# A change to a kernel

A Trainium2 kernel in raw Bass. Each change is traced through the code before it is run; then its result is given, and at the end why.

## The inputs

From the reference program:

~~~python
D_MODEL = 1024
BATCH = 1
SEQ = 256
DEPTH = 2
HEAD_DIM = 64
NSA_HEADS = 8
NSA_GROUPS = 2
NSA_HPG = NSA_HEADS // NSA_GROUPS
CMP_LEN = 32
CMP_STRIDE = 16
CMP_HIDDEN = 256
SEL_BLK = 64
N_SEL = 16
WINDOW = 512
DSA_HEADS = 8
DSA_KV_RANK = 128
IDX_HEADS = 8
IDX_DIM = 64
DSA_TOPK = 256
DIFF_HEADS = 8
DIFF_DIM = 64
D_FF = 4 * D_MODEL
NUM_BUCKETS = 32
MAX_DISTANCE = 128
REL_HEADS = NSA_HEADS + DSA_HEADS
QBLK = 128
N_EVEN = (DEPTH + 1) // 2
N_ODD = DEPTH // 2
ALPHA = (2 * DEPTH) ** 0.25
BETA = (8 * DEPTH) ** -0.25
NEG_INF = -1e30
BIG = 1e9
EPS = 1e-5
NSA_Q = NSA_HEADS * HEAD_DIM
NSA_KV = 2 * NSA_GROUPS * HEAD_DIM
NSA_GATE = NSA_HEADS * 3
DSA_Q = DSA_HEADS * HEAD_DIM
EVEN_SIZES = (NSA_Q, NSA_KV, NSA_KV, NSA_KV, NSA_GATE, DSA_Q, DSA_KV_RANK, IDX_HEADS * IDX_DIM, IDX_DIM, IDX_HEADS)
EVEN_IN = sum(EVEN_SIZES)
EVEN_OUT = NSA_Q + DSA_HEADS * HEAD_DIM
ODD_IN = 3 * DIFF_HEADS * 2 * DIFF_DIM
ODD_OUT = DIFF_HEADS * 2 * DIFF_DIM
DEPTH_2 = 1
CONV_W = 5
def setup_inputs(seed=0):
    out = dict(first_inputs(seed))
    for name, value in second_inputs(seed + 1).items():
        if name != "x":
            out[name + "_2"] = value
    return out
def setup_inputs(seed=0):
    import zlib
    import numpy as np
    out = dict(_drawn_inputs(seed))
    spreads = {}
    factors = {'nsa_pe_k': 19.988,
     'dsa_kv_norm': 8.0,
     'diff_subln': 8.0,
     'dn_out_norm_2': 11.687,
     'q_norm_2': 27.356,
     'k_norm_2': 27.284,
     'norm_mix_post_2': 3.6,
     'norm_mlp_pre_2': 13.642,
     'norm_mlp_post_2': 51.804}
    for name, (base, spread) in spreads.items():
        noise = np.random.default_rng([zlib.crc32(name.encode()), seed]).standard_normal(out[name].shape)
        drawn = base * np.exp(spread * noise) if base else spread * noise
        out[name] = __import__('jax').numpy.asarray(drawn.astype(out[name].dtype))
    for name, factor in factors.items():
        out[name] = (out[name] * factor).astype(out[name].dtype)
    return out
~~~

## The kernel

This version passes the check below. Parts that the changes do not touch are left out, as marked.

~~~python
import math
from contextlib import ExitStack
from functools import partial
import numpy as np
import concourse.bass as bass
from concourse import mybir
F32 = mybir.dt.float32
F32R = mybir.dt.float32r
ALU = mybir.AluOpType
ACT = mybir.ActivationFunctionType
AX_X = mybir.AxisListType.X
ROOTS = "natural_log_exp_and_others"
P = 128
D = 1024
KT = D // P
SEQ = 256
QT = SEQ // P
DFF = 4 * D
# ... lines 19 to 27 left out
CMP_LEN, CMP_STRIDE = 32, 16
# ... lines 29 to 31 left out
HALF = 64
# ... lines 33 to 37 left out
KW = SLOT // D
N_UP = DFF // CW
LAG = 2
US = 4
LEVELS = 7
JOIN = LEVELS - 1
# ... lines 44 to 57 left out
    at = np.where(dist >= 0, t5_bucket(dist), NUM_BUCKETS)
    return np.ascontiguousarray(rows[at].transpose(0, 2, 1))
def square_masks():
# ... lines 61 to 63 left out
    j = i // HALF * HALF + np.arange(HALF)[None, :]
    for back in (0, 1):
        for level in range(JOIN):
# ... lines 67 to 82 left out
for _name, _n in COLUMNS:
    COL_AT[_name] = (sum(n for _, n in COLUMNS[:len(COL_AT)]), _n)
N_COLS = sum(n for _, n in COLUMNS)
# ... lines 86 to 88 left out
        np.eye(P, dtype=np.float32), turn(inputs["c"]), turn(inputs["ada_b"]), turn(inputs["ln_g"]),
# ... lines 90 to 92 left out
class Signal:
    def __init__(self, nc, ctx, engine):
        self.nc, self.ctx, self.engine = nc, ctx, engine
# ... lines 96 to 98 left out
        self.counts, self.on = {}, None
    def stage(self, name):
        if name not in self.sems:
            self.sems[name] = self.ctx.enter_context(self.nc.semaphore(f"{self.engine}_{name}"))
        self.on = name
# ... lines 104 to 127 left out
    def at(self, name, times=1):
# ... lines 129 to 136 left out
    def take(self, e, name, signal, *told, hold=False):
        i = self.free.pop(0)
        if self.emptied[i] is not None:
            of, what = self.emptied[i]
            e.wait_ge(*of.at(*what))
        self.emptied[i] = (signal, told)
        self.by_name[name] = i
        if not hold:
            self.free.append(i)
        return self.t[i]
# ... lines 147 to 158 left out
        self.at, self.top = 0, 0
    def take(self, name, *shape, rows=P, dtype=F32, at=None):
        n = int(np.prod(shape))
        if at is None:
            at, self.at = self.at, self.at + -(-n // 8) * 8
        assert self.base + 4 * (at + n) <= self.end, (name, at, n, (self.end - self.base) // 4)
        self.top = max(self.top, at + n)
        t = self.nc.alloc_sbuf_tensor_at(name, [P, n], dtype, offset=self.base + 4 * at)
        a = t[0:rows, :]
        if len(shape) == 2:
            return a.rearrange("p (a b) -> p a b", a=shape[0])
        if len(shape) == 3:
            return a.rearrange("p (a b c) -> p a b c", a=shape[0], b=shape[1])
        return a
# ... lines 173 to 187 left out
WEIGHTS = [
# ... lines 189 to 191 left out
    *[c_ for i in range(4) for c_ in cols_of("od_w_in", 0, i * CW, D + i * CW, 2 * D + i * CW)],
# ... lines 193 to 200 left out
WIDTH = {"nsa_w2_k": HALF, "nsa_w2_v": HALF, "nsa_w1_k": 256, "nsa_w1_v": 256}
def piece_shape(piece):
    name, _, kind, *at_n = piece
    return (P, KT, sum(at_n[1::2])) if kind == "cols" else (P, at_n[1], WIDTH.get(name, D))
def raw_name(key):
    return "raw_" + (key if isinstance(key, str) else "_".join(str(k) for k in key))
# ... lines 207 to 213 left out
        at, n = at_n
        w = w[:, at * n:at * n + n, :]
    return np.ascontiguousarray(w).reshape(P, -1)
def program(nc, I, out):
    ctx = ExitStack()
    with ctx:
        mem = Memory(nc)
# ... lines 221 to 240 left out
        x_tok = mem.take("x_tok", QT, D)
# ... lines 242 to 257 left out
        n_tok = mem.take("n_tok", QT, D)
        y_tmp = mem.take("y_tmp", QT, D)
# ... lines 260 to 262 left out
        ln_rows = mem.take("ln_rows", 2, D)
        gate_rows = mem.take("gate_rows", 2, D)
# ... lines 265 to 289 left out
        v_cmp = mem.take("v_cmp", 2, HALF)
# ... lines 291 to 304 left out
        w2 = mem.take("w2", 2, 2, HALF, at=spare_at + 3568)
        ik_tok = mem.take("ik_tok", QT, HALF, at=spare_at + 3824)
# ... lines 307 to 315 left out
        late_at = phase_base + 160
        LATE = 9
        all_masks = mem.take("masks", 6 * P + (2 * JOIN + 1) * HALF, at=late_at)
        masks = all_masks[:, 0:6 * P].rearrange("p (a b) -> p a b", a=6)
        half_masks = all_masks[:, 6 * P:].rearrange("p (a b) -> p a b", a=2 * JOIN + 1)
        after = late_at + (6 + 2 * LEVELS) * P
        a_log_row, dtb_row = mem.take("a_log_row", 8, at=after), mem.take("dtb_row", 8, at=after + 8)
        qk_norm_row = mem.take("qk_norm_row", 2, 64, at=after + 16)
        rope = mem.take("rope", 3, 64, at=after + 144)
        meta_x = mem.take("meta_x", D, rows=META, at=after + 336)
# ... lines 326 to 328 left out
        IN2 = MLP1 + 2 * N_UP
        OUT2 = IN2 + 11
        MLP2 = OUT2 + 4
        assert len(WEIGHTS) == MLP2 + 2 * N_UP
        PLACE, BEFORE = [], []
        for c in range(len(WEIGHTS)):
            may = range(2 if c < MLP0 or IN2 + 9 <= c < MLP2 else 3)
# ... lines 336 to 348 left out
        LOADS = [
# ... lines 350 to 353 left out
            *mlp_loads(MLP0, {2 + 2 * i: a for i, a in enumerate(
# ... lines 355 to 357 left out
            *w(IN2, IN2 + 1, IN2 + 2), *raw_("ba"), *w(*range(IN2 + 3, OUT2 + 4)), *w(*range(MLP2, MLP2 + 2 * N_UP))]
# ... lines 359 to 361 left out
        BY_SELF = {("ada", 0, 4 + i // 2, i % 2): (name, LAND_OF[:i].count(name) + 1) for i, name in enumerate(LAND_OF)}
        LAND_BEFORE = {item: [o for o in BY_SELF if BY_SELF[o] == (name, nth - 1)] for item, (name, nth) in BY_SELF.items()}
        LOAD_AT = {item: k for k, item in enumerate(LOADS)}
        RING = [item for item in LOADS if item not in BY_SELF]
        RING_AT = {item: k for k, item in enumerate(RING)}
# ... lines 367 to 390 left out
        def low_made(c):
            return vec.at("low", c)
        def ring_free(item):
            if item[0] == "w":
                return low_made(item[1])
# ... lines 396 to 450 left out
        def keep_running(e, n, *name):
            if n:
                b = ps.take(e, ("idle", *name), pe, "idle", *name)
                for _ in range(n):
                    m = e.matmul(b[:, 0:P], ident, ident, start=True, stop=True)
                m.then_inc(*pe.up("idle", *name))
        def idle_products(e, b, n):
            for _ in range(n):
# ... lines 459 to 461 left out
        ADA_N = {a: n for n, a in enumerate(ADA_ORDER)}
# ... lines 463 to 533 left out
        HALVES = (slice(0, HALF), slice(HALF, P))
        PARTS = ((0, slice(0, P)), (1, slice(P, UC)))
        def project(e, c, dst, n=2):
            e.wait_ge(*low_made(c))
# ... lines 538 to 562 left out
        def ev_tensor(e):
# ... lines 564 to 566 left out
            for n, j in enumerate((0, 2, 1, 3)):
# ... lines 568 to 577 left out
            for i in range(2):
# ... lines 579 to 581 left out
                for t in range(QT):
                    for k in range(4 * i, 4 * i + 4):
                        m = e.matmul(ps.of(("kv", t))[:, 0:P + 8 + HALF], hT[:, k, tok(t)], w_[:, k, :], start=k == 0, stop=k == KT - 1)
# ... lines 585 to 596 left out
            for t in range(QT):
                m = e.transpose(b[0:HALF, tok(t)], ik_tok[:, t, :], ident)
# ... lines 599 to 633 left out
            for i in range(2):
                m = e.matmul(b[0:HALF, 0:30], w2[:, 0, i, :], gel[:, 0, i, :], start=i == 0, stop=i == 1)
# ... lines 636 to 672 left out
        def ev_scalar(e):
# ... lines 674 to 676 left out
            for i, (js, mine) in enumerate((((0, 2), range(0, 4)), ((1, 3), range(4, 6)))):
# ... lines 678 to 680 left out
                e.wait_ge(*landed.at("xT", i + 1))
# ... lines 682 to 700 left out
            for t in range(QT):
                e.activation(ik_tok[:, t, :], ps.of(("kv", t))[:, P + 8:P + 8 + HALF], ACT.Copy).then_inc(
                    *(act.up("ik_tok") if t else act.up()))
            for i in range(2):
                e.wait_ge(*pe.at("product", "raw", i))
                for g in range(2):
                    s_ = ps.of(("raw", i))[HALVES[g], :]
                    e.activation(raw[0:HALF, 2 * i + g, :], s_[:, 0:SEQ], ACT.Copy).then_inc(*act.up())
                    c = e.activation(raw[HALF:P, 2 * i + g, 0:SEQ - 1], s_[:, 1:SEQ], ACT.Copy)
# ... lines 710 to 715 left out
            e.activation(ikT[0:HALF, :], ps.of("ik")[0:HALF, 0:SEQ], ACT.Copy).then_inc(*act.up())
            e.activation(ikT[HALF:P, :], ps.of("ik")[0:HALF, 0:SEQ], ACT.Copy).then_inc(*act.up("ik"))
# ... lines 718 to 750 left out
            for half in range(2):
                c = e.activation(kcT[HALVES[half], :, :], ps.of("kc")[0:HALF, 0:30].rearrange("p (g n) -> p g n", g=2),
# ... lines 753 to 755 left out
            for base in range(0, P, 32):
                c = e.activation(v_cmp[base:base + NCMP, :, :],
                                 ps.of("vc")[0:NCMP, 0:2 * HALF].rearrange("p (g n) -> p g n", g=2), ACT.Copy)
# ... lines 759 to 774 left out
        def ev_vector(e):
# ... lines 776 to 791 left out
            for i in range(2):
# ... lines 793 to 797 left out
                if i:
                    e.wait_ge(*vec.at("mod", 0, i))
                    e.wait_ge(*landed.at("xT", 2))
# ... lines 801 to 892 left out
        def ev_gpsimd(e):
# ... lines 894 to 911 left out
            first = (2 * P - 1 - (P + CMP_LEN - 1)) // CMP_STRIDE + 1
            e.wait_ge(*pool.at("bc_blank"))
            e.wait_ge(*landed.at("bias", 2))
            e.tensor_copy(bc[:, 0:8, 0:first], bias[:, 0:8, P + CMP_LEN - 1::CMP_STRIDE]).then_inc(*pool.up())
# ... lines 916 to 978 left out
        def out_multiply(e, tag, c, src, t, first, last):
            w_ = weights(c)
            for kk, (h_, l_) in enumerate(src):
                for half in range(2):
                    cs = half_cols(half)
                    m = split_mm(e, ps.of((tag, t, half))[:, :], (h_[:, tok(t)], l_[:, tok(t)]),
                                 (w_[0][:, kk, cs], w_[1][:, kk, cs]), first and kk == 0, last and kk == KW - 1)
            return m
        def out_step(e, tag, c, src, first):
            e.wait_ge(*low_made(c))
            for t in range(QT):
                m = out_multiply(e, tag, c, src, t, first, False)
            m.then_inc(*pe.up("used", c))
        def out_half(e, tag, c, src, t, half, last):
            w_, cs = weights(c), half_cols(half)
            for kk, (h_, l_) in enumerate(src):
# ... lines 995 to 997 left out
        def out_tail(e, tag, cs, srcs, second=None, whole=True):
            e.wait_ge(*low_made(cs[0]))
            if whole:
                out_multiply(e, tag, cs[0], srcs[0], 0, False, False)
            for t in range(QT):
                for half, name in enumerate(("out_half", "out")):
# ... lines 1004 to 1007 left out
                    if t == 0 and half == 0:
                        e.wait_ge(*low_made(cs[1]))
# ... lines 1010 to 1028 left out
        def two_values_tensor(e, d):
            h, branch = NSA[2 * d]
            g, c0, i = h // 4, BRANCH[branch][1], h // 2
            v_ = lambda t: v_sw[:, t, c0 + g * HALF:c0 + (g + 1) * HALF]
# ... lines 1033 to 1050 left out
        def attention_tensor(e):
            for d in range(8):
# ... lines 1053 to 1059 left out
                elif d < 3:
                    if d == 1:
                        e.wait_ge(*low_made(7))
# ... lines 1063 to 1090 left out
            for step in range(2, 8 + 4):
# ... lines 1092 to 1111 left out
                if h >= 0:
# ... lines 1113 to 1118 left out
                    e.matmul(ps.of(pair)[HALVES[h % 2], 0:SEQ], w_uv[:, h * HALF:(h + 1) * HALF], olat[:, h % 2, :],
# ... lines 1120 to 1185 left out
        def attention_vector(e):
# ... lines 1187 to 1242 left out
            for h in range(2):
# ... lines 1244 to 1246 left out
                for _ in range(2):
# ... lines 1248 to 1250 left out
            for step in range(2, 8 + 4):
# ... lines 1252 to 1258 left out
                if step < 8:
                    for _ in range(2):
# ... lines 1261 to 1308 left out
        def feature_high(e, by, tag, t, i, dst, halves_, at, rows=P):
# ... lines 1310 to 1312 left out
        def feature_low(e, tag, t, i, dst, halves_, at, rows=P):
# ... lines 1314 to 1329 left out
        def norm_scalar(e, tag, c0):
            g, b = mod_cols[:, 0, :], mod_cols[:, 1, :]
            for t in range(QT):
# ... lines 1333 to 1339 left out
                e.activation(n_tok[:, t, 512:D], y_tmp[:, t, 512:D], ACT.Identity, scale=rstd, bias=shift).then_inc(
# ... lines 1341 to 1418 left out
        def mlp_tensor(e, tag, base, between, behind, beside={}):
            u_of = lambda i: [(uH[:, i % US * KW + k, :], uL[:, i % US * KW + k, :]) for k in range(KW)]
            for step in range(N_UP + LAG):
                if step < N_UP:
                    c = up_at(base, step)
                    b = ps.take(e, ("up", tag, step), act, "relu", tag, step)
                    e.wait_ge(*low_made(c))
# ... lines 1426 to 1498 left out
        def pair_product(e, i, part):
            c = OD + 3 * i + part
            b = ps.take(e, ("pair", i, part), act, "pair", i, part)
            e.wait_ge(*low_made(c))
# ... lines 1503 to 1510 left out
        def diff_tensor(e):
# ... lines 1512 to 1522 left out
            for step in range(STEPS):
# ... lines 1524 to 1558 left out
                if step == 9:
                    e.wait_ge(*low_made(OD_OUT + 1))
# ... lines 1561 to 1685 left out
            lower_weights(e, OD_OUT + 3)
            pair_norm(3)
            for i in (2, 3):
                pair_low(i)
            lower_weights(e, MLP1)
        TT_ROWS = (P, P, META)
        TOK_AT = (META, META + P, 0)
        mem.at = after_cols
        cT = mem.take("cT", 12, L2)
        av = mem.take("av", 3, P)
        ba = mem.take("ba", 3, 16)
        st2 = mem.take("st2", 3, 24)
        ex_row = mem.take("ex_row", 8)
        assert mem.at <= after_cols + 2 * QT * D
        two_at = mem.at = after_cols + 2 * QT * D
        u2T = mem.take("u2T", KT, L2)
        meta_n = mem.take("meta_n", D, rows=META)
        assert mem.at <= ln_at
        conv = mem.take("conv", 12, L2 + 4)
        kv_tok = mem.take("kv_tok", 3, 2, 512)
        z_tok = mem.take("z_tok", QT, 512)
        aqk_at = mem.at
        aqk = mem.take("aqk", 3, 10, 64)
        assert mem.at <= late_at, (mem.at, late_at)
        BUFS = ("a", "qk", "aT", "qk_last", "x", "xT", "w", "bv", "bek", "kdec", "qdec", "s")
        mem.at = two_at
        d1_at = [split_at[i // 4] + i % 4 * 512 for i in range(8)] + [split_at[i // 2] + KT * L2 + i % 2 * 512 for i in range(4)]
        first_bufs = [{n: mem.take(f"d0_{n}", 4, P) for n in BUFS},
                      {n: mem.take(f"d1_{n}", 4, P, at=d1_at[i]) for i, n in enumerate(BUFS)}]
        assert mem.at <= two_at + KT * L2 + D + 12 * (L2 + 4)
# ... lines 1716 to 1723 stand in the diff
                      "x": mem.take(f"d{d}_x_meta", 8, META, at=early_at[d] + 3 * 512 + 3 * 64),
                      "kdec": mem.take(f"d{d}_kdec_meta", 4, P, at=after + 336 + d * 512),
                      "bv": last_bufs[d]["bv"], "bek": last_bufs[d]["bek"]} for d in range(2)]
        buf = {(d, t): (meta_bufs if t == 2 else first_bufs if t == d else last_bufs)[d] for d in range(2) for t in range(3)}
        state = [first_bufs[d]["s"] for d in range(2)]
        mem.at = phase_base + 4640
        aT = mem.take("aT", 4, SEQ)
        akT = mem.take("akT", 2, L2)
        rot_at = mem.at
        rot = mem.take("rot", 10, 64)
        sqk = mem.take("sqk", 10, 64)
        rst = mem.take("rst", 3, 10)
        q_scale = mem.take("q_scale", QT, 8)
        o_acc = mem.take("o_acc", QT, 512)
        dst_ = {(d, t): mem.take(f"d{d}{t}_st", 6, 4) for d in range(2) for t in range(3)}
        assert mem.at <= phase_base + 4640 + 2 * SLOT
        za = [mem.take(f"za{i}", 2, L2, at=aqk_at + i * 2 * L2) for i in range(2)]
        paT = [mem.take(f"paT{i}", 2, UC, at=(rot_at, aqk_at + 4 * L2)[i]) for i in range(2)]
        ast = [mem.take(f"ast{i}", 2, 4, at=rot_at + 2 * UC + 8 * i) for i in range(2)]
        assert 4 * L2 + 2 * UC <= 3 * 10 * 64 and 2 * UC + 16 <= 2 * 10 * 64
        mem.at = after_cols
        n_end = mem.take("n_end", QT, D)
        h_end = mem.take("h_end", KT, SEQ)
        post_mlp = mem.take("post_mlp", D)
        st3 = mem.take("st3", QT, 16)
        relu_end = mem.take("relu_end", 2, 512)
        post_mix = mem.take("post_mix", D, at=after + 336)
        post = (post_mix, post_mlp)
        wH, wL = halves(0, KT, L2)
# ... lines 1753 to 1759 left out
        def meta_norm_scalar(e):
# ... lines 1761 to 1763 left out
            rsqrt(e, rms[0:META, 1, 2:3], rms[0:META, 0, 2:3], 1.0 / D, eps6)
# ... lines 1765 to 1776 left out
        def two_norms_scalar(e):
            for t in range(QT):
# ... lines 1779 to 1785 left out
                e.activation(stats[:, t, 20:21], sums[:, 0:1], ACT.Identity, bias=eps6, scale=1.0 / D).then_inc(*act.up())
                e.wait_ge(*vec.at("x", "m1", t, 1))
                e.activation(n_tok[:, t, 512:D], x_tok[:, t, 512:D], ACT.Square, accum_out=sums[:, 1:2]).then_inc(*act.up())
                e.wait_ge(*act.now())
                rsqrt(e, rms[:, 1, t:t + 1], sums[:, 1:2], 1.0 / D, stats[:, t, 20:21], "rms", t)
# ... lines 1791 to 1801 left out
            round_weights(e, IN2 + 1)
        def two_norms_vector(e):
# ... lines 1804 to 1818 left out
            def second_norm(t):
                e.wait_ge(*act.at("rms", t))
                e.tensor_scalar(n_tok[:, t, 512:D], x_tok[:, t, 512:D], rms[:, 1, t:t + 1], None, ALU.mult).then_inc(
# ... lines 1822 to 1835 left out
            lower_weights(e, IN2 + 1)
        def conv_product(e, c, i0):
            e.wait_ge(*low_made(c))
            for i in range(2):
                b = ps.take(e, ("conv", i0 + i), act, "conv", i0 + i)
                if c == IN2 and i == 0:
# ... lines 1842 to 1846 left out
        def rows_product(e, c, name):
            e.wait_ge(*low_made(c))
# ... lines 1849 to 1872 left out
        def in_tensor(e, axial, ahead):
# ... lines 1874 to 1880 left out
            for n, i0 in enumerate((4, 6, 0, 2, 8, 10)):
                conv_product(e, IN2 + n, i0)
# ... lines 1883 to 1891 left out
            e.wait_ge(*low_made(IN2 + 6))
            for t in range(3):
                b = ps.take(e, ("akv", t), act, "akv", t)
                m = token_product3(e, weights(IN2 + 6), CW, w_split, slice(TOK_AT[t], TOK_AT[t] + P), b[:, 0:CW])
                m.then_inc(*pe.up("akv", t))
            pe.also("used", IN2 + 6)
            norm_sums(e, 1)
            norm_sums(e, 0)
            rows_product(e, IN2 + 7, "aq0")
            steps_of(ahead, 1)
            rows_product(e, IN2 + 8, "aq1")
            steps_of(ahead, 2)
            rows_product(e, IN2 + 9, "z0")
            rows_tensor(e, 0)
            steps_of(ahead, 1)
            rows_product(e, IN2 + 10, "z1")
# ... lines 1908 to 1916 left out
        def in_scalar(e, axial, ahead):
# ... lines 1918 to 1926 left out
            conv_copies(IN2, 4)
            conv_copies(IN2 + 1, 6)
            silu(1)
            conv_copies(IN2 + 2, 0)
            conv_copies(IN2 + 3, 2)
            silu(0)
            conv_copies(IN2 + 4, 8)
            conv_copies(IN2 + 5, 10)
            round_weights(e, IN2 + 8)
# ... lines 1936 to 1951 left out
            for half in range(2):
                round_weights(e, IN2 + 9 + half)
# ... lines 1954 to 1962 left out
            for half in range(2):
# ... lines 1964 to 1966 left out
                if half == 0:
                    rows_scalar(e, 0)
                    steps_of(ahead, 1)
                    round_weights(e, OUT2)
# ... lines 1971 to 1973 left out
        def in_vector(e, axial, ahead):
# ... lines 1975 to 1987 left out
            lower_weights(e, IN2 + 2)
            lower_weights(e, IN2 + 3)
            taps(1)
            lower_weights(e, IN2 + 4)
            lower_weights(e, IN2 + 5)
# ... lines 1993 to 2000 left out
            for c in range(IN2 + 6, IN2 + 9):
# ... lines 2002 to 2028 left out
            lower_weights(e, IN2 + 9)
            steps_of(ahead, 2)
            lower_weights(e, IN2 + 10)
# ... lines 2032 to 2035 left out
            lower_weights(e, OUT2)
# ... lines 2037 to 2056 left out
        def steps_of(axial, n):
            for _ in range(n):
# ... lines 2059 to 2065 left out
            return b[0:C, :].rearrange("p (h c) -> p h c", h=4)[:, :, 0:C if n is None else n]
        def per_head(c):
            return c.unsqueeze(2).broadcast_to([c.shape[0], 4, P])
        def by_half(b, rows, n, at=0, groups=4):
            return b[rows, at:at + groups * HALF].rearrange("p (g c) -> p g c", g=groups)[:, :, 0:n]
        def halves_of(k, B, C, real, back):
            if not real:
                return (slice(0, C),), None, None, B["x"][0:C], B["w"][0:C, :, 0:C]
            x = B["x"].rearrange("p a b -> p (a b)").rearrange("p (g c) -> p g c", g=8)
            w = B["w"].rearrange("p a b -> p (a b)")[:, 0:4 * HALF].rearrange("p (g c) -> p g c", g=4)
            return HALVES, HALVES[back], HALVES[1 - back], x, w
        def turns(real, l):
            return real and l < JOIN - 1
        before = {(0, 0): (0, 2), (0, 1): (0, 0), (1, 1): (1, 2), (1, 0): (1, 1)}
        def delta_tensor(e, d, t, first):
            C, back, cols_, real, v_ = of_chunk(d, t)
            k = (d, t)
            B, S = buf[k], state[d]
            n_levels = LEVELS if real else 4
            M1 = masks[0:C, back, 0:C]
            parts, near, far, xs, ws = halves_of(k, B, C, real, back)
            N = HALF if real else C
            at = lambda h: slice(h * HALF, h * HALF + N)
            g = ba[0:C, t, 8 + 4 * d:12 + 4 * d]
            four = lambda b: [b[0:C, h * P:h * P + C] for h in range(4)]
            b = ps.take(e, ("gc", k), act, "e_tot_in", k)
            e.wait_ge(*vec.at("bg"))
            if t == 2:
                e.wait_ge(*landed.at("late", LATE))
# ... lines 2095 to 2101 stand in the diff
            n = P if real else C
            b = ps.take(e, ("R", k), act, "a", k)
            e.wait_ge(*act.at("w", k))
            for h in range(4):
                m = e.transpose(b[0:n, h * P:h * P + C], B["w"][0:C, h, 0:n], ident[0:C, 0:C])
            m.then_inc(*pe.up("R", k))
            yield
            b = ps.take(e, ("K", k), vec, "a", k)
            e.wait_ge(*vec.at("l2", 0))
            for h, o in enumerate(four(b)):
                m = e.matmul(o, cT[:, 4 + h, cols_], cT[:, 4 + h, cols_], start=True, stop=True)
            m.then_inc(*pe.up("K", k))
            yield
            b = ps.take(e, ("aT", k), act, "aT", k)
            e.wait_ge(*vec.at("a", k))
            for h, o in enumerate(four(b)):
                m = e.transpose(o, B["a"][0:C, h, 0:C], ident[0:C, 0:C])
            m.then_inc(*pe.up("aT", k))
            yield
            if k == (0, 2):
                keep_running(e, 6, "x", k)
            for l in range(1, n_levels):
                b = ps.take(e, ("w", k, l), vec, "w", k, l)
                e.wait_ge(*vec.at("x", k, l - 1))
                if l == 1:
                    e.wait_ge(*act.at("aT", k))
                for h in range(4):
                    if l == JOIN:
                        m = e.matmul(b[far, at(h)], B["aT"][near, h, far], xs[near, h, :], start=True, stop=True)
                    else:
                        for r in parts:
                            m = e.matmul(b[r, at(h)], B["aT"][r, h, r], xs[r, h, :], start=True, stop=True)
# ... lines 2134 to 2136 left out
                e.wait_ge(*vec.at("xT", k, l - 1))
                b = ps.take(e, ("xT", k, l), vec, "xT", k, l)
                for h in range(4):
                    if l == JOIN:
                        m = e.matmul(b[near, at(h)], ws[far, h, :], B["xT"][far, h, far], start=True, stop=True)
# ... lines 2142 to 2145 left out
                    if not turns(real, l):
                        for r in parts:
                            m = e.matmul(b[r, at(4 + h)], ws[r, h, :], xs[r, 4 + h, :], start=True, stop=True)
                m.then_inc(*pe.up("xT", k, l))
                yield
            if real:
                b = ps.take(e, ("qk", k), vec, "qk", k)
                for h, o in enumerate(four(b)):
# ... lines 2154 to 2158 left out
                e.wait_ge(*vec.at("xT", k, n_levels - 1))
                for h, o in enumerate(four(b)):
                    m = e.matmul(o, B["bek"][:, h, :], B["xT"][:, h, :], start=True, stop=True)
# ... lines 2162 to 2164 left out
            if real:
                e.wait_ge(*act.at("nw", k))
                e.wait_ge(*vec.at("s", before[k]))
            else:
                e.wait_ge(*vec.at("xT", k, n_levels - 1))
                e.wait_ge(*act.at("rows", k))
            for h in range(4):
                o = b[0:C, tok(h)]
                m = e.matmul(o, B["xT"][:, h, :] if real else xs[:, 4 + h, :], B["bv"][0:C, h, :], start=True, stop=not real)
                if real:
                    m = e.matmul(o, B["x"][:, h, :], S[:, h, :], start=False, stop=True)
            m.then_inc(*pe.up("vn", k))
            yield
            if real:
                b = ps.take(e, ("o", k), vec, "o_acc", k)
                e.wait_ge(*pool.at("qdec", k))
                e.wait_ge(*act.at("vn", k))
                e.wait_ge(*vec.at("qk", k))
                for h in range(4):
                    e.matmul(b[:, tok(h)], B["qdec"][:, h, :], S[:, h, :], start=True, stop=False)
                    m = e.matmul(b[:, tok(h)], B["qk"][:, h, :], B["bek"][:, h, :], start=False, stop=True)
                m.then_inc(*pe.up("o", k))
                if not first:
                    return
            else:
                e.wait_ge(*act.at("vn", k))
            b = ps.take(e, ("s", k), vec, "s", k)
            e.wait_ge(*act.at("kdec", k))
            for h in range(4):
                m = e.matmul(b[:, tok(h)], B["kdec"][0:C, h, :], B["bek"][0:C, h, :], start=True, stop=True)
            m.then_inc(*pe.up("s", k))
            yield
        def delta_scalar(e, d, t, first):
            C, back, cols_, real, v_ = of_chunk(d, t)
            k = (d, t)
            B, S, st = buf[k], state[d], dst_[k]
            n_levels = LEVELS if real else 4
# ... lines 2202 to 2208 stand in the diff
                        *(act.up(*told) if h == 3 else act.up()))
            b = ps.of(("gc", k))
            e.wait_ge(*pe.at("gc", k))
            e.activation(gc[0:C], b[0:C, 0:4], ACT.Copy).then_inc(*act.up("gc", k))
            e.activation(e_last, b[:, 4:8], ACT.Exp).then_inc(*act.up())
            e.activation(e_tot[0:C], b[0:C, 4:8], ACT.Copy).then_inc(*act.up("e_tot_in", k))
            e.wait_ge(*act.at("gc", k))
            e.activation(B["w"][0:C, :, 0:n], gc[0:C].unsqueeze(2).broadcast_to([C, 4, n]), ACT.Copy).then_inc(*act.up("w", k))
            e.wait_ge(*vec.at("e_tot", k))
            e.activation(e_tot[0:C], e_tot[0:C], ACT.Exp).then_inc(*act.up())
            e.activation(e_gc[0:C], gc[0:C], ACT.Exp).then_inc(*act.up("e_gc", k))
            yield
            e.wait_ge(*vec.at("R", k))
            if real:
                e.activation(B["qdec"], ps.of(("R", k))[:, :].rearrange("p (h c) -> p h c", h=4), ACT.Exp).then_inc(*act.up("qdec", k))
            e.activation(v_("a"), v_("a"), ACT.Exp, scale=-1.0).then_inc(*act.up("a", k))
            yield
            if k == (0, 2):
                round_weights(e, OUT2 + 1)
            if k == (0, 0):
                e.activation(B["qk"], B["qk"], ACT.Exp).then_inc(*act.up("qk", k))
            yield
            e.wait_ge(*pe.at("aT", k))
            e.activation(v_("aT"), by_head(ps.of(("aT", k)), C), ACT.Copy).then_inc(*act.up("aT", k))
            if real and k != (0, 0):
                e.activation(B["qk"], B["qk"], ACT.Exp).then_inc(*act.up("qk", k))
            yield
            for l in range(1, n_levels):
                if l == rows_level:
                    if not first:
                        e.wait_ge(*pe.at("s", (d, 2)))
                    e.wait_ge(*vec.at("bg", k))
                    if real:
                        scaled_rows("bv", 1, beta)
                    else:
                        scaled_rows("bv", 1, beta, "rows", k)
                yield
                if l == rows_level:
                    if real:
                        scaled_rows("bek", 0, bg, "rows", k)
                if l == rows_level + 1 and first:
                    scaled_rows("kdec", 0, e_tot, "kdec", k)
                yield
            if real:
                e.wait_ge(*pe.at("nw", k))
                e.activation(B["x"], by_head(ps.of(("nw", k)), P), ACT.Copy, scale=-1.0).then_inc(*act.up("nw", k))
                yield
            e.wait_ge(*pe.at("vn", k))
            if t == 2:
                e.wait_ge(*low_made(OUT2 + 1))
            e.activation(B["bek"][0:C], by_head(ps.of(("vn", k)), C, P), ACT.Copy).then_inc(*act.up("vn", k))
            yield
            if real and not first:
                return
            yield
        def delta_vector(e, d, t, first):
            C, back, cols_, real, v_ = of_chunk(d, t)
            k = (d, t)
            B, S, st = buf[k], state[d], dst_[k]
            n_levels = LEVELS if real else 4
            gc, e_tot, e_gc, e_last, bg = (st[:, i, :] for i in range(5))
            beta = ba[0:C, t, 4 * d:4 * d + 4]
            parts, near, far, xs, ws = halves_of(k, B, C, real, back)
            N = HALF if real else C
            level = lambda l, back_, r: wide(half_masks[r, JOIN * back_ + l, 0:N])
            def turn_inverse(l):
                e.wait_ge(*vec.at("x", k, l))
                e.transpose(xs[:, 4:8, :].rearrange("p a b -> p (a b)"), xs[:, 0:4, :].rearrange("p a b -> p (a b)")).then_inc(
                    *vec.up("xT", k, l))
            e.wait_ge(*act.at("e_tot_in", k))
            e.tensor_tensor(e_tot[0:C], e_tot[0:C], gc[0:C], ALU.subtract).then_inc(*vec.up("e_tot", k))
            e.wait_ge(*act.at("e_gc", k))
            e.tensor_tensor(bg[0:C], e_gc[0:C], beta, ALU.mult).then_inc(*vec.up("bg", k))
            yield
            Rv = ps.of(("R", k))[:, :].rearrange("p (h c) -> p h c", h=4)
            e.wait_ge(*pe.at("R", k))
            for h in range(4):
                e.scalar_tensor_tensor(B["a"][0:C, h, 0:C], Rv[0:C, h, 0:C], gc[0:C, h:h + 1], masks[0:C, 2 + back, 0:C],
                                       ALU.subtract, ALU.max).then_inc(*vec.up())
                if real:
                    e.scalar_tensor_tensor(B["qk"][0:C, h, 0:C], Rv[0:C, h, 0:C], gc[0:C, h:h + 1], masks[0:C, 4 + back, 0:C],
                                           ALU.subtract, ALU.min).then_inc(*vec.up())
            vec.also("R", k)
            yield
            K = ps.of(("K", k))
            e.wait_ge(*act.at("a", k))
            e.wait_ge(*pe.at("K", k))
            for h in range(4):
                e.scalar_tensor_tensor(B["a"][0:C, h, 0:C], K[0:C, h * P:h * P + C], beta[:, h:h + 1], B["a"][0:C, h, 0:C],
                                       ALU.mult, ALU.mult).then_inc(*vec.up())
# ... lines 2299 to 2304 stand in the diff
                lower_weights(e, OUT2 + 1)
            if not real:
                e.wait_ge(*act.at("aT", k))
                e.tensor_tensor(xs[:, 4:8, :], B["aT"][0:C, :, 0:C], level(0, back, parts[0]), ALU.mult).then_inc(*vec.up())
            n_x = 4 if real else 8
            vec.also("x0", k)
            e.wait_ge(*vec.at("x0", k))
            e.tensor_tensor(xs[:, 0:n_x, :], half_masks[0:C, 2 * JOIN, 0:N].unsqueeze(1).broadcast_to([C, n_x, N]), xs[:, 0:n_x, :],
                            ALU.subtract).then_inc(*vec.up("x", k, 0))
            if real:
                turn_inverse(0)
            else:
                vec.also("xT", k, 0)
            yield
            for l in range(1, n_levels):
                b = ps.of(("w", k, l))
                e.wait_ge(*pe.at("w", k, l))
                if l == JOIN:
                    e.tensor_copy(ws[far], by_half(b, far, N)).then_inc(*vec.up("w", k, l))
                else:
                    e.tensor_tensor(ws, by_half(b, slice(0, C), N), level(l, 1 - back, slice(0, C)), ALU.mult).then_inc(*vec.up("w", k, l))
                yield
                b = ps.of(("xT", k, l))
                e.wait_ge(*pe.at("xT", k, l))
                if l == JOIN:
                    e.tensor_scalar(B["xT"][near, :, far], by_half(b, near, N), -1.0, None, ALU.mult).then_inc(*vec.up("xT", k, l))
                elif l == JOIN - 1:
                    e.tensor_tensor(xs[near, 0:4, :], xs[near, 0:4, :], by_half(b, near, N), ALU.subtract).then_inc(*vec.up("x", k, l))
                    for r in parts:
                        e.tensor_tensor(B["xT"][r, :, r], xs[r, 4:8, :], by_half(b, r, N, 4 * HALF), ALU.subtract).then_inc(*vec.up())
                    vec.also("xT", k, l)
                elif l == n_levels - 1:
                    e.tensor_tensor(xs[:, 4:8, :], xs[:, 4:8, :], by_half(b, slice(0, C), N, 4 * HALF), ALU.subtract).then_inc(
                        *vec.up("xT", k, l))
                elif turns(real, l):
                    e.tensor_tensor(xs[:, 0:4, :], xs[:, 0:4, :], by_half(b, slice(0, C), N), ALU.subtract).then_inc(*vec.up("x", k, l))
                    turn_inverse(l)
                else:
                    e.tensor_tensor(xs, xs, by_half(b, slice(0, C), N, 0, 8), ALU.subtract).then_inc(*vec.up("x", k, l))
                    vec.also("xT", k, l)
                yield
            if real:
                e.wait_ge(*act.at("qk", k))
                e.wait_ge(*pe.at("qk", k))
                e.tensor_tensor(B["qk"], B["qk"], by_head(ps.of(("qk", k)), P), ALU.mult).then_inc(*vec.up("qk", k))
                yield
            yield
            if real:
                e.wait_ge(*pe.at("o", k))
                b = ps.of(("o", k))[:, :]
                if first:
                    e.tensor_copy(o_acc[:, t, :], b).then_inc(*vec.up("o_acc", k))
                else:
                    e.tensor_tensor(o_acc[:, t, :], o_acc[:, t, :], b, ALU.add).then_inc(*vec.up("o_acc", k))
                    return
            b = ps.of(("s", k))
            e.wait_ge(*pe.at("s", k))
            if real:
                for h in range(4):
                    e.scalar_tensor_tensor(S[:, h, :], S[:, h, :], e_last[:, h:h + 1], b[:, tok(h)], ALU.mult,
                                           ALU.add).then_inc(*vec.up())
                vec.also("s", k)
# ... lines 2367 to 2373 stand in the diff
                for k, start in [c for c in waiting if c[1] == n]:
                    live.append(ahead if k == (0, 0) else chunks(*k, k[1] == 2 or k[0] == k[1]))
                waiting = [c for c in waiting if c[1] > n]
                steps, done, left = (2 if n < 6 or n % 2 else 1), 0, []
                for i, c in enumerate(live):
                    if next(c, "end") != "end":
                        left.append(c)
                    while done * len(live) < steps * (i + 1):
                        next(axial, None)
                        done += 1
                live = left
                n += 1
            for _ in axial:
                pass
        AXIAL = [(pair, t) for pair in range(4) for t in range(QT)]
        def axial_tensor(e):
            for t in range(3):
                r = TT_ROWS[t]
                yield
                yield
                yield
                yield
                if t < 2:
                    b = ps.take(e, ("aT", t), act, "aT", t)
                    e.wait_ge(*pool.at("rot", t))
                    for i in range(4):
                        m = e.transpose(b[:, tok(i)], rot[:, 2 * i:2 * i + 2, :].rearrange("p a b -> p (a b)"), ident)
                    m.then_inc(*pe.up("aT", t))
                b = ps.take(e, ("akT", t), act, "akT", t)
# ... lines 2403 to 2405 left out
            for step in range(len(AXIAL) + 2):
                u = step - 2
                if u >= 0:
# ... lines 2409 to 2414 left out
                    for kt in range(3):
                        r = TT_ROWS[kt]
                        for i, lo in enumerate(HALVES):
# ... lines 2418 to 2434 left out
                if u < len(AXIAL):
# ... lines 2436 to 2440 left out
                    for i, lo in enumerate(HALVES):
                        e.matmul(ps.of(("alogits", u, i))[:, 0:L2], aT[lo, pair, tok(t)], akT[lo, pair // 2, :],
                                 start=True, stop=True).then_inc(*pe.up("alogits", u, i))
                    yield
        def axial_scalar(e):
# ... lines 2446 to 2449 left out
            for t in range(3):
# ... lines 2451 to 2461 left out
                if t < 2:
                    e.wait_ge(*pe.at("aT", t))
                    e.activation(aT[:, :, tok(t)], ps.of(("aT", t))[:, :].rearrange("p (a b) -> p a b", a=4), ACT.Copy).then_inc(
                        *act.up("aT", t))
# ... lines 2466 to 2479 left out
                    if u >= 2:
                        e.wait_ge(*pe.at("avalues", u - 2))
                    for i in range(2):
                        b, p_ = ps.of(("aturn", u, i)), paT[u % 2][:, i, :]
                        e.wait_ge(*pe.at("aturn", u, i))
                        e.activation(p_[:, 0:SEQ], b[:, 0:SEQ], ACT.Copy).then_inc(*act.up())
                        e.activation(p_[0:META, SEQ:UC], b[0:META, SEQ:UC], ACT.Copy).then_inc(
                            *(act.up("paT", u) if i else act.up()))
                    yield
                u = step
                if u < len(AXIAL):
                    pair, t = AXIAL[u]
                    z, st = za[u % 2], ast[u % 2]
                    if u >= 2:
                        e.wait_ge(*pe.at("aturn", u - 2, 1))
                    e.wait_ge(*vec.at("amax", u))
                    for i in range(2):
                        h = 2 * pair + i
                        e.activation(z[:, i, :], ps.of(("alogits", u, i))[:, 0:L2], ACT.Exp, bias=st[:, i, 0:1],
                                     scale=q_scale[:, t, h:h + 1], accum_out=st[:, i, 1:2]).then_inc(*act.up("ae", u, i))
                    for i in range(2):
                        e.wait_ge(*vec.at("arecip", u, i))
                        e.activation(z[:, i, :], z[:, i, :], ACT.Copy, scale=st[:, i, 2:3]).then_inc(*act.up("ap", u, i))
                    yield
        def rotate_vector(e, t):
            r, h0 = TT_ROWS[t], 0 if t < 2 else 8
            e.wait_ge(*act.at("rot_square", t))
            e.tensor_reduce(rst[0:r, 0, h0:10], sqk[0:r, h0:10, :], AX_X, ALU.add).then_inc(*vec.up("rot_sum", t))
        def blank_gpsimd(e, d, t):
# ... lines 2509 to 2514 stand in the diff
            e.wait_ge(*pool.now())
            e.wait_ge(*act.at("qdec", (d, t)))
            e.tensor_tensor(B["qdec"], B["qdec"], cT[:, 0:4, rows_of(t)], ALU.mult).then_inc(*pool.up("qdec", (d, t)))
        def rotate_gpsimd(e, t):
            r, h0 = TT_ROWS[t], 0 if t < 2 else 8
            x_, sq_ = aqk[0:r, t, h0:10, :], sqk[0:r, h0:10, :]
            n = 10 - h0
            k_ = x_[:, n - 2:n, :]
            e.wait_ge(*pool.now())
            e.wait_ge(*act.at("rot_square", t))
            if t < 2:
                e.tensor_tensor(x_[:, 0:8, :], x_[:, 0:8, :], qk_norm_row[0:r, 0:1, :].broadcast_to([r, 8, 64]), ALU.mult).then_inc(
                    *pool.up())
            e.tensor_tensor(k_, k_, qk_norm_row[0:r, 1:2, :].broadcast_to([r, 2, 64]), ALU.mult).then_inc(*pool.up("rot_k", t))
            e.wait_ge(*act.at("rot_root", t))
            e.wait_ge(*pool.at("rot_k", t))
            e.tensor_tensor(k_, k_, rst[0:r, 1, 8:10].unsqueeze(2).broadcast_to([r, 2, 64]), ALU.mult).then_inc(*pool.up("rot_in", t))
            if t < 2:
                e.tensor_scalar(q_scale[:, t, :], rst[:, 1, 0:8], SCALE, None, ALU.mult).then_inc(*pool.up("q_scale", t))
            turned = lambda v: v.rearrange("p n (a s d) -> p n a s d", a=2, s=2)
            lo_, hi_ = (turned(x_)[:, :, :, i, :] for i in range(2))
            o_lo, o_hi = (turned(rot[0:r, h0:10, :])[:, :, :, i, :] for i in range(2))
            tmp, tmp2 = (sq_[:, :, 32 * i:32 * i + 32].rearrange("p n (a d) -> p n a d", a=2) for i in range(2))
            cos, sin = (rope[0:r, t, 32 * i:32 * i + 32].rearrange("p (a d) -> p a d", a=2).unsqueeze(1).broadcast_to([r, n, 2, 16])
                        for i in range(2))
            e.wait_ge(*vec.at("rot_sum", t))
            e.wait_ge(*pool.at("rot_in", t))
            e.tensor_tensor(tmp, hi_, sin, ALU.mult).then_inc(*pool.up())
            e.tensor_tensor(tmp2, lo_, sin, ALU.mult).then_inc(*pool.up("rot_sin", t))
# ... lines 2544 to 2588 left out
        def end_tensor(e):
            out_begin(e, "y2")
            for n, i in enumerate((2, 3)):
                e.wait_ge(*vec.at("o", "axial", 2 * i + 1))
                out_step(e, "y2", OUT2 + n, heads_of(i), n == 0)
# ... lines 2594 to 2601 left out
            out_tail(e, "y2", (OUT2 + 2, OUT2 + 3), (heads_of(0), heads_of(1)))
# ... lines 2603 to 2617 left out
        def post_norm_scalar(e, tag, t, beside=()):
            st = st3[:, t, :]
            for half in range(2):
# ... lines 2621 to 2623 left out
                if half == 0:
                    scale = 1.0 / D if tag == "y2" else st[:, 11:12]
# ... lines 2626 to 2636 left out
        def mlp_length_scalar(e):
            for t in range(QT):
# ... lines 2639 to 2642 left out
                e.activation(st[:, 9:10], st[:, 8:9], ACT.Ln, bias=eps6[:, 0:1], scale=1.0 / D).then_inc(*act.up())
# ... lines 2644 to 2647 left out
                e.activation(st[:, 11:12], st[:, 11:12], ACT.Copy, scale=1.0 / D).then_inc(*act.up("mlp_length", t))
        def end_scalar(e):
# ... lines 2650 to 2653 left out
            round_weights(e, OUT2 + 2)
# ... lines 2655 to 2658 left out
            round_weights(e, OUT2 + 3)
# ... lines 2660 to 2686 left out
        def end_vector(e):
# ... lines 2688 to 2698 left out
            lower_weights(e, OUT2 + 2)
# ... lines 2700 to 2703 left out
            lower_weights(e, OUT2 + 3)
# ... lines 2705 to 2798 left out
        def row_loads(e, ln):
# ... lines 2800 to 2803 left out
            for i, name in enumerate(("ln_g", "ln_b")):
                e.dma_start(ln_rows[:, i, :], I[name][ln // 2, ln % 2].partition_broadcast(P)).then_inc(*landed.up("ln_rows"))
        def early_loads(e):
            e.dma_start(hT[:, 0:4, :], I["xT"][:, 0:4, :]).then_inc(*landed.up("xT"))
        def second_loads(e):
            e.dma_start(hT[:, 4:8, :], I["xT"][:, 4:8, :]).then_inc(*landed.up("xT"))
# ... lines 2810 to 2840 left out
        BESIDE = {2: early_loads, 4: second_loads, LOAD_AT["ada", 0, 5, 0]: lambda e: gate_load(e, 0, 0), LOAD_AT["ada", 0, 6, 1]: compression_loads, LOAD_AT["ada", 0, 8, 0]: mixer_loads,
# ... lines 2842 to 2845 left out
                  LOAD_AT["w", MLP1 + 8]: late_loads, LOAD_AT["w", OUT2 + 2]: post_mix_load,
                  LOAD_AT["w", MLP2 + 4]: post_mlp_load}
        DELTA_ENDS = {("w", OUT2 + 2): lambda: pe.at("xT", (0, 1), LEVELS - 1), ("w", OUT2 + 3): lambda: pe.at("xT", (1, 0), LEVELS - 1),
                      ("w", MLP2): lambda: pe.at("o", (0, 1)), ("w", MLP2 + 1): lambda: pe.at("o", (1, 0))}
        def sync(e):
            e.dma_start(cols_t, I["columns"][:, :]).then_inc(*landed.up("cols"))
            for k, item in enumerate(LOADS):
# ... lines 2853 to 2873 left out
        for engine in (tensor, scalar, vector, gpsimd, sync):
# ... lines 2875 to 2889 left out
def prepare(inputs):
# ... lines 2891 to 2893 left out
    arrays["xT"] = np.ascontiguousarray(np.asarray(inputs["x"])[0].T.reshape(KT, P, SEQ).transpose(1, 0, 2))
# ... lines 2895 to 2898 left out
    for i, piece in enumerate(WEIGHTS):
# ... lines 2900 to 2907 left out
def kernel(**inputs):
# ... lines 2909 to 2914 left out
    out = nc.dram_tensor("out", (1, SEQ, D), F32, kind="ExternalOutput").ap()
# ... lines 2916 to 2918 left out
~~~

## The check

Each version is built for the chip and then run in the instruction-level simulator with its race detector on. The run must end, and the outputs must be finite and agree with the reference within bounds. A version can fail by a data race, a semaphore race, a deadlock, NaN or inf, wrong values, a read of memory that it has not written, or a refusal by the build. The simulator fills memory that was never written with NaN and refuses most reads of bytes that still belong to an earlier tile. The race detector takes semaphore waits and drains, with what follows from them, as order. Queue order serves between TensorE's matmuls and transposes, except in the row-tile case below; on another engine it does not order a compute instruction's write after an earlier compute instruction's read, whatever the distance. It also counts as data races, when nothing orders them, two engines on one PSUM bank and 32-partition quadrant, reads included; two matmuls from different row tiles of one tiling mode into one bank and quadrant; and two Pool instructions in which different Q7 cores both read or both write the same 16 partitions, the cores being counted from each operand's start partition. A wait on an engine's compute instruction covers its earlier compute instructions. Most reads of SBUF or PSUM bytes last written under another tensor's name are refused, padding included.

## Change 1, to the kernel above

~~~diff
--- before.py
+++ after.py
@@ -1716,8 +1716,9 @@
         early_at = [RING_ENDS[(RING_AT["w", OUT2 + 2] + d) % SLOTS] - SLOT for d in range(2)]
         late_bufs = [RING_ENDS[(RING_AT["w", OUT2 + 4] + d) % SLOTS] - SLOT for d in range(2)]
         last_bufs = [{**{n: mem.take(f"d{d}_{n}_last", 4, P, at=early_at[d] + i * 512) for i, n in enumerate(("a", "aT", "w"))},
-                      **{n: mem.take(f"d{d}_{n}_last", 4, P, at=late_bufs[d] + i * 512) for i, n in enumerate(("x", "xT", "bek", "qdec"))},
+                      **{n: mem.take(f"d{d}_{n}_last", 4, P, at=late_bufs[d] + i * 512) for i, n in enumerate(("x", "xT", "bek"))},
                       "bv": mem.take(f"d{d}_bv_last", 4, P, at=after_cols + 8 * L2 + d * 512),
+                      "qdec": mem.take(f"d{d}_qdec_last", 4, P, at=(late_at + 6 * P + (2 * JOIN + 1) * HALF, after + 336 + D)[d]),
                       "qk": first_bufs[d]["qk_last"]} for d in range(2)]
         meta_bufs = [{**{n: mem.take(f"d{d}_{n}_meta", 4, META, at=early_at[d] + 3 * 512 + i * 64)
                          for i, n in enumerate(("a", "aT", "w"))},
@@ -2095,7 +2096,7 @@
                 e.wait_ge(*act.at("kv_tok", 1, 1))
                 e.wait_ge(*low_made(IN2 + 10))
             elif not first:
-                e.wait_ge(*low_made(OUT2 + 1))
+                e.wait_ge(*low_made(IN2 + 10))
             e.matmul(b[0:C, 0:4], M1, g, start=True, stop=True)
             e.matmul(b[:, 4:8], ones[0:C, :], g, start=True, stop=True).then_inc(*pe.up("gc", k))
             yield
@@ -2202,7 +2203,7 @@
             gc, e_tot, e_gc, e_last, bg = (st[:, i, :] for i in range(5))
             beta = ba[0:C, t, 4 * d:4 * d + 4]
             n = P if real else C
-            rows_level = 1 if first else 3
+            rows_level = 1 if first else 4
             def scaled_rows(name, kv, scale, *told):
                 for h in range(4):
                     e.activation(B[name][0:C, h, :], kv_tok[0:C, t, kv, tok(h)], ACT.Copy, scale=scale[0:C, h:h + 1]).then_inc(
@@ -2299,6 +2300,8 @@
             vec.also("a", k)
             yield
             e.wait_ge(*vec.at("a", k))
+            if real and not first:
+                e.wait_ge(*low_made(OUT2 + 1))
             for r in parts:
                 e.tensor_tensor(xs[r, 0:4, :], B["a"][r, :, r], level(0, 1 - back, r), ALU.mult).then_inc(*vec.up())
             if k == (0, 2):
@@ -2367,7 +2370,7 @@
             else:
                 e.tensor_copy(S, by_head(b, P)).then_inc(*vec.up("s", k))
             yield
-        CHUNKS = (((0, 2), 0), ((1, 2), 0), ((0, 0), 0), ((1, 1), 0), ((0, 1), 4), ((1, 0), 4))
+        CHUNKS = (((0, 2), 0), ((1, 2), 0), ((0, 0), 0), ((1, 1), 0), ((0, 1), 1), ((1, 0), 2))
         def beside_axial(chunks, axial, ahead):
             live, waiting, n = [], list(CHUNKS), 0
             while live or waiting:
@@ -2509,6 +2512,8 @@
             back = d
             e.wait_ge(*pool.now())
             e.wait_ge(*act.at("w", (d, t)))
+            if d != t:
+                e.wait_ge(*low_made(OUT2 + 1))
             e.memset(buf[d, t]["xT"][HALVES[1 - back], :, HALVES[back]], 0.0).then_inc(*pool.up("blank", (d, t)))
         def decay_gpsimd(e, d, t):
             B = buf[d, t]
~~~

### Trace

1. Hunks.
 - `last_bufs`: `qdec` leaves ring slot `late_bufs[d]` for `late_at+1600` (d=0) and `after+336+D` (d=1).
 - `delta_tensor`: last chunks wait for `low_made(IN2 + 10)`, not `OUT2 + 1`.
 - `delta_scalar`: `rows_level` goes from 3 to 4.
 - `delta_vector`: a new wait on `low_made(OUT2 + 1)` before `xs`.
 - `CHUNKS`: (0,1) starts at 1 and (1,0) at 2, both formerly 4.
 - `blank_gpsimd`: the same wait before the `xT` memset.

2. Does new `qdec` overlap a printed tile? `masks` takes 6·128+13·64=1600 elements, so d=0 fills late_at+1600..2112, below `after`=late_at+2560. `meta_x`, `post_mix` and `kdec_meta` end at after+1360. d=1 fills after+1360..1872, which is phase_base+4080..4592, below `aT` at 4640. The whole tile is written by the scalar `Exp` before Pool reads it. Lines 326 to 328 are left out; nothing printed overlaps.

3. Who now protects the ring tiles? `w`, `a` and `aT` follow `pe gc`, behind `IN2 + 10`, the same wait that guards the metadata tiles in those slots. `x` has the new vector wait. `xT` has the Pool wait, and vector's writes follow its own wait. `bek` is written by ScalarE with no new wait. (0,2) has four opening segments and six level segments, so its `if t == 2: e.wait_ge(*low_made(OUT2 + 1))` sits in segment 11, n=10. (0,1) starts at n=1; level 4 is segments 11 and 12, so `bv` is at n=11 and `bek` at n=12. ScalarE has passed that wait, so `bek` closes.

4. Can the early start hang? `bv` waits for `pe.at("s", (d, 2))`. On TensorE that is segment 12, n=11, emitted by the older chunk before anything of (0,1). Its own input, `act vn`, comes at n=10. For (1,0) `bv` falls at n=12. Level 3 would have asked at n=9, hence the 4. The vector wait for `OUT2 + 1` is at n=4; `lower_weights(e, OUT2 + 1)` is emitted at n=3. Pool's wait is no stricter than the old chain through `w`. No cycle shows.

5. State order: real chunks reach `vn` in segment 18 and `o` plus `s` in 19, by the scalar and vector counts. (0,0) comes from `ahead` and may be further along. (0,1) asks for `vec s` of (0,0) at n=18, after TensorE emitted that `s`, so it can be met. (1,0) asks for `s` of (1,1) at n=19; (1,1) did it at n=18. Closed.

6. Ring refill: `OUT2 + 2` and `OUT2 + 3` wait for the last `xT` product, after `a`, `aT` and `w` are read; `MLP2` waits for `o`, after `x`, `xT` and `bek`. Closed.

7. What about `o_acc`? (1,1) does `e.tensor_copy(o_acc[:, t, :], b)` with t=1 on VectorE at n=18. (0,1) then does `e.tensor_tensor(o_acc[:, t, :], o_acc[:, t, :], b, ALU.add)`, also t=1, at n=19. The only printed wait in the add's own segment is `pe.at("o", k)`. The Trainium skill's VectorE page says the DRAIN does not make a same-engine read-after-write safe, so a wait chain is needed.

8. Old chain: (0,1) `o` stood at n=22, and TensorE had already waited for `vec s` of (1,1) in `vn` of (1,0) at n=21. That increment follows the copy, so the add was ordered.

9. New chain: `o` of (0,1) is at n=19, while `vn` of (1,0) is also at n=19 and later in `live`. Before `o`, TensorE has waited for `vec s` of (0,0), `vec qk` of (0,1) from n=17, and `act vn` of (0,1). None follows the n=18 copy in VectorE order. `vec xT` of (1,0) is from n=17 too.

10. Could another path close it? Bank reuse: between the two `o` takes lie `s`, `vn`, `qk`, `nw` and a few axial takes; only with about seven or more would the eight banks come round. An axial step at n=18 could carry a later vector tick through ScalarE's `amax` wait, or hold a vector self-wait. Axial vector code and the axial head start are left out, so this stays open.

11. Ranking: space, ring ownership and progress close. The fault found is the `o_acc` add of (0,1) against the copy of (1,1): `CHUNKS` starts 1 and 2 remove the wait that ordered it. No printed line restores it, though an unseen axial wait might. The forecast is a data race on `o_acc`, with real doubt.

Verdict before the run: it fails with a data race (chance of passing: 49 in 100).

### Result

The version passed the check. It also gave the right result on a Trainium2 chip.

## Why change 1 passed

A near version failed with a data race:

~~~text
RaceCondition: Single-core race (core 0)
WRITE(ring3_58) without proper synchronization with prior op WRITE(d0_qdec_last_173) which is Pool instruction #120, but this WRITE is only synchronized with Pool instructions through #116. The current op is SDMA packets on HWDGE queue of SP (qSPDynamicHW) engines 0,1,2,3,4,5,6,7,8,9,10,11,12,13,14,15 (#195 on engine 0).
Prior Instruction I-12662 :  PL TensorTensor wait:S[scalar_delta]>=51 out=[dt.float32@d0_qdec_last_173_set:[[512, 128], [1, 512]]] in=[dt.float32@d0_qdec_last_173_set:[[512, 128], [1, 512]], dt.float32@cT_137_set+144:[[3264, 128], [272, 4], [1, 128]]] op=AluOpType.mult  update:S[gpsimd_two]++1
[cut]
~~~

From that version to this one:

~~~diff
--- before.py
+++ after.py
@@ -1716,7 +1716,8 @@
         early_at = [RING_ENDS[(RING_AT["w", OUT2 + 2] + d) % SLOTS] - SLOT for d in range(2)]
         late_bufs = [RING_ENDS[(RING_AT["w", OUT2 + 4] + d) % SLOTS] - SLOT for d in range(2)]
-        last_bufs = [{**{n: mem.take(f"d{d}_{n}_last", 4, P, at=early_at[d] + i * 512) for i, n in enumerate(("a", "qdec", "w"))},
-                      **{n: mem.take(f"d{d}_{n}_last", 4, P, at=late_bufs[d] + i * 512) for i, n in enumerate(("x", "xT", "bek", "aT"))},
+        last_bufs = [{**{n: mem.take(f"d{d}_{n}_last", 4, P, at=early_at[d] + i * 512) for i, n in enumerate(("a", "aT", "w"))},
+                      **{n: mem.take(f"d{d}_{n}_last", 4, P, at=late_bufs[d] + i * 512) for i, n in enumerate(("x", "xT", "bek"))},
                       "bv": mem.take(f"d{d}_bv_last", 4, P, at=after_cols + 8 * L2 + d * 512),
+                      "qdec": mem.take(f"d{d}_qdec_last", 4, P, at=(late_at + 6 * P + (2 * JOIN + 1) * HALF, after + 336 + D)[d]),
                       "qk": first_bufs[d]["qk_last"]} for d in range(2)]
         meta_bufs = [{**{n: mem.take(f"d{d}_{n}_meta", 4, META, at=early_at[d] + 3 * 512 + i * 64)
@@ -2230,6 +2231,4 @@
             yield
             e.wait_ge(*pe.at("aT", k))
-            if real and not first:
-                e.wait_ge(*low_made(OUT2 + 1))
             e.activation(v_("aT"), by_head(ps.of(("aT", k)), C), ACT.Copy).then_inc(*act.up("aT", k))
             if real and k != (0, 0):
~~~

The riskiest point is the end of `qdec`'s life. `decay_gpsimd` multiplies it in place, and TensorE reads it only in the `o` product: `e.matmul(b[:, tok(h)], B["qdec"][:, h, :], S[:, h, :], start=True, stop=False)`. The early slots are refilled sooner: `("w", OUT2 + 2): lambda: pe.at("xT", (0, 1), LEVELS - 1)` follows `o` in no way.

The near version put `qdec` in `early_at`. Its message shows an SP DMA writing `ring3_58` over `d0_qdec_last_173`, with Pool ordered only through #116 while the multiply is #120. The load is likely that of `OUT2 + 2`; the message does not name the item. The rule comes from the code and the message: a refill must follow the last access of everything in its slot.

Here `"qdec": mem.take(..., at=(late_at + 6 * P + (2 * JOIN + 1) * HALF, after + 336 + D)[d])` takes it out of the ring. It can therefore also be written before the `OUT2 + 1` wait. `aT` returns to the early slot; its last reader, the `w` product at `JOIN`, precedes the awaited `xT`.

`x`, `xT` and `bek` stay in the late slots, whose refill waits for `pe.at("o", ...)`.

The trace in hindsight. Step 11 went wrong: "The `o_acc` add of (0,1) against the copy of (1,1)" was made the forecast although step 10 had left it open. The removed chain of step 8 was real, but one lost path was taken for a lost order.

A printed hint pointed the other way. At n=19 two axial steps are due, and `while done * len(live) < steps * (i + 1)` runs one after the first live chunk, the ending (1,1) or an older one, before (0,1)'s add. ScalarE's `e.wait_ge(*vec.at("amax", u))` precedes its `ae` increment, so a VectorE wait on `ae` after a new `amax` would cover the n=18 copy. That is the likely order; the vector half is not printed.

The counts of steps 2 to 5 hold. Step 6 is right but thin: it never compares `qdec`'s late `o` read with the early slots' `xT` release, the constraint the near version broke.

To carry over. When a tile moves between reused slots, compare the slot's refill wait with the tile's last access, in-place writes by other engines included. When a start shift removes one ordering chain, look for another before forecasting a race.
